# A change to a kernel

A Trainium2 kernel in raw Bass. Each change is traced through the code before it is run; then its result is given, and at the end why.

## The inputs

From the reference program:

~~~python
D_MODEL = 1024
BATCH = 1
SEQ = 256
DEPTH = 2
GRID_W = 64
CTX_LEN = 256
N_MIXERS = 3
Q_BLOCK = 128
ROPE_THETA = 10000.0
NORM_EPS = 1e-6
N_MOD = 6
MLA_HEADS = 8
MLA_Q_LORA = 512
MLA_KV_LORA = 256
MLA_NOPE = 128
MLA_ROPE = 64
MLA_V = 128
CONV_WIDTH = 3
CONV_DIM = D_MODEL
GQA_HEADS = 16
GQA_KV_HEADS = 8
GQA_HEAD_DIM = 128
MOE_GROUPS = 4
MOE_EXPERTS_PER_GROUP = 8
MOE_EXPERTS = MOE_GROUPS * MOE_EXPERTS_PER_GROUP
MOE_TOP_K = 2
MOE_FF = 512
MOE_BLOCK = 128
HEAD_DIM = 64
ATTN_Q_HEADS = D_MODEL // (2 * HEAD_DIM)
ATTN_KV_HEADS = max(1, ATTN_Q_HEADS // 4)
RET_HEADS = D_MODEL // (2 * HEAD_DIM)
ATTN_WIDTH = ATTN_Q_HEADS * HEAD_DIM
KV_WIDTH = ATTN_KV_HEADS * HEAD_DIM
RET_WIDTH = RET_HEADS * HEAD_DIM
MIX_WIDTH = ATTN_WIDTH + RET_WIDTH
IN_WIDTH = ATTN_WIDTH + 2 * KV_WIDTH + 4 * RET_WIDTH
WINDOW = 128
ATTN_BLOCK = 128
RET_CHUNK = 128
RET_THETA = 10000.0
D_FF = ((8 * D_MODEL // 3 + 127) // 128) * 128
LN_EPS = 1e-5
GN_EPS = 1e-6
def setup_inputs(seed=0):
    out = dict(first_inputs(seed))
    for name, value in second_inputs(seed + 1).items():
        if name != "x":
            out[name + "_2"] = value
    return out
def setup_inputs(seed=0):
    import zlib
    import numpy as np
    out = dict(_drawn_inputs(seed))
    spreads = {}
    factors = {'mla_g_q': 8.0,
     'mla_g_kv': 6.688,
     'moe_b_group': 12.473,
     'attn_sinks_2': 37.618,
     'norm_ffn_g': 3.768,
     'moe_b_expert': 6.032}
    for name, (base, spread) in spreads.items():
        noise = np.random.default_rng([zlib.crc32(name.encode()), seed]).standard_normal(out[name].shape)
        drawn = base * np.exp(spread * noise) if base else spread * noise
        out[name] = __import__('jax').numpy.asarray(drawn.astype(out[name].dtype))
    for name, factor in factors.items():
        out[name] = (out[name] * factor).astype(out[name].dtype)
    return out
~~~

## The kernel

This version passes the check below. Parts that the changes do not touch are left out, as marked.

~~~python
from contextlib import ExitStack
import concourse.bass as bass
import numpy as np
from concourse import mybir
F32 = mybir.dt.float32
F32R = mybir.dt.float32r
I32 = mybir.dt.int32
BF16 = mybir.dt.bfloat16
ACT = mybir.ActivationFunctionType
ALU = mybir.AluOpType
X = mybir.AxisListType.X
P = 128
D = 1024
KD = D // P
TL = 256
TA = 512
NORM_EPS = 1e-6
HEADS = 8
# ... lines 19 to 23 left out
GROUPS, PER_GROUP = 4, 8
EXPERTS = GROUPS * PER_GROUP
FF = 512
FT = FF // P
CAP = P // 4
HALF_FF = FF // 2
# ... lines 30 to 34 left out
ALPHA = (2 * LAYERS) ** 0.25
LN_EPS, GN_EPS = 1e-5, 1e-6
MASKED = -1e30
# ... lines 38 to 52 stand in the diff
    f = np.float32
    ident = np.eye(P, dtype=f)
    ones = np.ones((P, P), f)
    before = np.triu(np.ones((P, P), f), 1)
# ... lines 57 to 59 left out
    half = (np.arange(P)[:, None] // CAP - 2).astype(f)
    base = np.concatenate([ident, ones, before, iota, place, half], axis=1)
# ... lines 62 to 68 left out
    turn = np.zeros((P, P), f)
# ... lines 70 to 73 left out
    mla = np.concatenate([cos, sin, turn], axis=1)
# ... lines 75 to 112 left out
class Signal:
    def __init__(self, sem, base=0, per_turn=0):
        self.sem, self.base, self.n, self.per_turn = sem, base, base, per_turn
class Lane:
    def __init__(self, eng, line, spare):
        self.eng, self.line, self.spare, self.turn, self.last = eng, line, spare, None, None
# ... lines 119 to 123 left out
    def inc(self, ins, signal=None):
# ... lines 125 to 127 left out
        self.last = (signal, signal.n - signal.base)
    def join(self):
        self.wait(*self.last)
    def settle(self):
        self.eng.sem_inc(self.spare.sem, 1)
def program(nc, xT, vec, base_c, mla_c, mix_c, w, out):
    ctx = ExitStack()
    with ctx:
        used_bytes = [FIRST_BYTE]
        def place(name, shape, dt, at):
            return nc.alloc_sbuf_tensor_at(name, shape, dt, offset=at)
        def sb(name, shape, dt=F32):
            at = used_bytes[0]
            used_bytes[0] += (4 * int(np.prod(shape[1:])) + 31) // 32 * 32
            return place(name, shape, dt, at)
        def sig(name, per_turn=0):
            return Signal(ctx.enter_context(nc.semaphore(name)), 0, per_turn)
        reused = {}
        def shared(name, count, turns=0):
            if name not in reused:
                reused[name] = [ctx.enter_context(nc.semaphore(name)), 0]
            sem, base = reused[name]
            reused[name][1] += count
# ... lines 151 to 156 stand in the diff
        VECS = sb("VECS", [P, VEC_WIDTH])
        BASE = sb("BASE", [P, 4 * P + 13])
        RS = sb("RS", [P, 2, TA])
        MOD = [sb(f"MOD{l}", [P, 48, 2]) for l in range(2)]
        GAIN = [sb(f"GAIN{l}", [P, 2, KD, 2]) for l in range(2)]
        ARENA_W = 17496
        EXTRA_AT = ARENA_W - EXTRA * SLOT
        arena_at = used_bytes[0]
        arena = sb("arena", [P, ARENA_W])
        ps = ctx.enter_context(nc.psum_tensor("ps", [P, 8, 512], F32))
        IDENT, ONES, BEFORE, IOTA = (BASE[:, i * P:(i + 1) * P] for i in range(4))
        PLACE = BASE[:, 4 * P:4 * P + 12].rearrange("p (c t) -> p c t", c=3)
# ... lines 169 to 176 stand in the diff
                assert used[0] <= ARENA_W, (used[0], ARENA_W)
                return arena[:, at:at + width]
            take.used = lambda: used[0]
            return take
        const_in = sig("const_in")
        x_in = sig("x_in")
# ... lines 183 to 189 stand in the diff
        loads, frees, arrivals, place_of, before = [], [], [], [], []
        second_stack = []
        def slot(n):
            at = place_of[n]
            if at < RING:
# ... lines 195 to 205 stand in the diff
            dst = slot(n)[:, 0:width]
            if len(shape) == 2:
                dst = dst.rearrange("p (k n) -> p k n", k=shape[0])
            elif len(shape) == 3:
                dst = dst.rearrange("p (k a n) -> p k a n", k=shape[0], a=shape[1])
            parts = [(dst, src)] if len(shape) == 2 else [(dst[:, :, a, :], src[:, :, a, :]) for a in range(shape[1])]
            loads.append(parts)
            slot_in[at].n += 16 * len(parts)
            arrivals.append(slot_in[at].n)
            signal, value, turn = (*freed_by, 0)[:3]
            frees.append((signal.sem, signal.base + signal.per_turn * turn + value))
            return n
        def columns(weight, c0, c1):
            return weight[:, c0:c1].rearrange("(k p) n -> p k n", p=P)
        def slot_ready(L, n, later=0):
            L.wait(slot_in[place_of[n]], arrivals[n] + later * slot_in[place_of[n]].per_turn)
        PER_LAYER_STAGES = 6
        counters = {"pe": 0, "act": 0, "dve": 0}
        def begin(L, name):
            s = counters[name]
            if s:
                value = 3 * s
                if L.turn is not None:
                    value = L.turn * (3 * PER_LAYER_STAGES) + value
                L.eng.wait_ge(stages_done.sem, value)
                if L.turn is not None:
                    L.settle()
        def end(L, name):
            if L.last:
                L.join()
            L.eng.sem_inc(stages_done.sem, 1)
# ... lines 237 to 247 left out
        class Opening:
            SLOTS = 4
            def __init__(self):
                self.cond = sig("mod_cond")
                self.rows = sig("mod_rows")
                self.rows_kept = sig("mod_rows_kept")
                self.turned = sig("mod_turned")
                self.sq_act = shared("norm_sq_act", 4)
                self.sq_dve = shared("norm_sq_dve", 4)
                self.sums = shared("norm_sums", 1)
                self.var = shared("norm_var", 1)
                self.std = shared("norm_std", 1)
                self.scaled = shared("norm_scaled", 8)
                self.gains = sig("open_gains")
                self.done_lat = sig("open_done_lat")
                self.done_ctx = sig("open_done_ctx")
                self.conds = sig("open_conds")
                self.first = len(loads)
                for s in range(self.SLOTS):
                    plan(columns(w["w_mod"][0], 512 * s, 512 * (s + 1)), (KD, 512), (self.rows, s + 1), s)
# ... lines 268 to 351 left out
        def make_gain(L, l, which):
            g = vcol("norm_ffn" if which else "norm_mix", KD, KD * l).unsqueeze(2).to_broadcast([P, KD, 2])
            at = KD * (3 * which + 1)
            return L.eng.scalar_tensor_tensor(out=GAIN[l][:, which], in0=MOD[l][:, at:at + KD, :], scalar=1.0, in1=g,
                                              op0=ALU.add, op1=ALU.mult)
        class LaterMods:
# ... lines 358 to 360 left out
            def __init__(self):
                self.summed = sig("later_summed")
                self.turned = sig("later_turned")
                self.rows = sig("later_rows")
                self.rows_kept = sig("later_rows_kept")
                self.rows_turned = sig("later_rows_turned")
                self.slots = []
            def plan(self, *places):
                for at in places:
                    i = len(self.slots)
                    l, s = self.SLOTS[i]
                    if i in self.STREAMED:
                        freed_by = (self.rows, self.STREAMED.index(i) + 1)
                    else:
                        freed_by = (self.summed, KD * (self.SUMMED.index(i) + 1))
                    self.slots.append(plan(columns(w["w_mod"][l], 512 * s, 512 * (s + 1)), (KD, 512), freed_by, at))
# ... lines 377 to 401 left out
            def keep_rows(self, L, j):
                L.eng.wait_ge(self.rows.sem, j + 1)
                if j:
                    L.eng.wait_ge(self.rows_turned.sem, j)
# ... lines 406 to 411 left out
            def pieces(self, i, rows):
                l, s = self.SLOTS[i]
                return [(TL + 2 * (4 * s + t - 16 if l == 0 else 32 + 4 * s + t), rows[:, t * P:(t + 1) * P]) for t in range(4)]
        class EarlyLayerNorm:
            FIRST = 4
            def __init__(self, i):
                self.i = i
                self.split = stream_split(i + 1, 1)
                self.centre = shared("ln_centre", 1, 2)
                self.ready = shared("ln_sums_ready", 3, 2)
                self.kept = shared("ln_kept", 3, 2)
                self.less_mean = shared("ln_less_mean", KD, 2)
                self.mean = shared("ln_mean", 1, 3)
                self.centred = shared("ln_centred", KD, 3)
                self.squares = shared("norm_sq_act", KD, 3)
                self.sums = shared("norm_sums", 1, 3)
                self.var = shared("norm_var", 1, 3)
                self.std = shared("norm_std", 1, 3)
                self.scaled = shared("norm_scaled", KD, 3)
                self.done = shared("norm_done", KD, 3)
# ... lines 432 to 514 left out
        def stream_split(use, per_turn):
            return [Signal(s.sem, KD * use, 3 * KD * per_turn) for s in (x_high, x_split)]
# ... lines 517 to 522 left out
        class Norm:
            def __init__(self, name, l, which, tokens):
                self.l, self.which, self.T = l, which, tokens
                plain = which == 2
                self.split = stream_split(0, 0)
                self.squares = shared("norm_sq_act", KD)
                self.partial = shared("norm_partial", 1 if name in ("norm1", "norm3") else 0)
                self.sums = shared("norm_sums", 1)
                self.var = shared("norm_var", 1)
                self.std = shared("norm_std", 1)
                self.scaled = shared("norm_scaled", KD)
                self.done = shared("norm_done", 0 if plain else KD * tokens // TL)
# ... lines 535 to 630 left out
        class LayerNorm:
            def __init__(self, i):
                self.i = i
                self.banks = (2, 3)
                self.split = stream_split(i + 1, 1)
                self.mean = shared("ln_mean", 1, 3)
                self.centred = shared("ln_centred", KD, 3)
                self.squares = shared("norm_sq_act", KD, 3)
                self.sums = shared("norm_sums", 1, 3)
                self.var = shared("norm_var", 1, 3)
                self.std = shared("norm_std", 1, 3)
                self.scaled = shared("norm_scaled", KD, 3)
                self.done = shared("norm_done", KD, 3)
# ... lines 644 to 657 left out
            def act(self, L):
# ... lines 659 to 663 left out
                L.inc(L.eng.activation(RS[:, 0, 0:TL], RS[:, 0, 0:TL], ACT.Sqrt), self.std)
                for k in range(KD):
                    L.wait(self.scaled, k + 1)
                    L.inc(L.eng.activation(XT[:, k, 0:TL], XT[:, k, 0:TL], ACT.Identity,
                                           bias=LNP[:, (2 * self.i + 1) * KD + k:(2 * self.i + 1) * KD + k + 1]), self.done)
                    if k:
                        stream_high(L, self.done, k - 1, self.split)
                stream_high(L, self.done, KD - 1, self.split)
                end(L, "act")
            def dve(self, L):
# ... lines 674 to 676 left out
                if self.next:
                    stage, later = self.next
                    stage.split_weights(L, UNITS - 1, later)
                L.wait(self.sums, 1)
                L.inc(L.eng.tensor_scalar(RS[:, 0, 0:TL], ps[:, self.banks[1], 0:TL], LN_EPS / ALPHA ** 2, None, ALU.add), self.var)
                L.wait(self.std, 1)
                L.inc(L.eng.reciprocal(RS[:, 0, 0:TL], RS[:, 0, 0:TL]))
                L.join()
                for k in range(KD):
                    L.inc(L.eng.scalar_tensor_tensor(out=XT[:, k, 0:TL], in0=LN_TILES[:, k, 0:TL],
                                                     scalar=LNP[:, 2 * self.i * KD + k:2 * self.i * KD + k + 1],
                                                     in1=RS[:, 0, 0:TL], op0=ALU.mult, op1=ALU.mult), self.scaled)
                    if k >= 2:
                        stream_low(L, k - 2, self.split)
                for k in (KD - 2, KD - 1):
# ... lines 692 to 713 stand in the diff
        OT = A
        COS, SIN, TURN = MLAC[:, 0:TL], MLAC[:, TL:2 * TL], MLAC[:, 2 * TL:2 * TL + P]
        MAXS, NEG, DEN, RDEN = ([SMALL[:, 4 * i + 2 * b:4 * i + 2 * b + 2] for b in range(2)] for i in range(4))
        class Mla:
            PAIRS, UNITS_Q = 4, 8
            def __init__(self, later):
# ... lines 720 to 739 left out
                self.outs_copied = shared("outs_kept", 8)
# ... lines 741 to 758 left out
            def pe(self, L):
                pe, later = L.eng, self.later
                pe.wait_ge(mla_in.sem, 16)
                def squares_sum(first, count, bank, width):
                    for c in range(count):
                        L.eng.wait_ge(self.squares.sem, first + c + 1)
# ... lines 765 to 868 left out
                def outputs(u):
                    if u:
                        L.eng.wait_ge(self.outs_copied.sem, u)
# ... lines 872 to 889 left out
                def later_rows(u):
                    if u:
                        L.eng.wait_ge(self.outs_copied.sem, u)
# ... lines 893 to 900 left out
                for u in range(self.UNITS_Q):
# ... lines 902 to 904 left out
                    if u % 2 == 0:
                        if p + 1 < self.PAIRS:
                            queries(p + 1)
                        else:
                            L.eng.wait_ge(self.q_ready.sem, self.PAIRS)
                            L.eng.wait_ge(self.outs_copied.sem, 6)
# ... lines 911 to 921 left out
                L.eng.wait_ge(self.outs_copied.sem, self.UNITS_Q)
# ... lines 923 to 1011 left out
            def dve(self, L):
# ... lines 1013 to 1015 left out
                def square_latents(i):
                    for c in range(2, 6) if i else range(2):
                        L.eng.wait_ge(self.copied.sem, c + 1 if c < 2 else c + 3)
                        src = CKV[:, c, :] if c < 2 else CQ[:, c - 2, :]
# ... lines 1020 to 1077 left out
                done = 58
# ... lines 1079 to 1093 left out
                L.eng.wait_ge(self.outs_copied.sem, self.UNITS_Q)
# ... lines 1095 to 1098 left out
                for m in range(KD):
# ... lines 1100 to 1103 left out
                    if m:
                        norms[1].dve_add_square(L, m - 1)
                    last = min(done + 3, total)
                    later.steps(L, done, last)
                    done = last
                later.steps(L, done, total)
                end(L, "dve")
            def second_layer(self, L):
# ... lines 1112 to 1114 left out
                for which in range(2):
                    L.inc(make_gain(L, 1, which))
        def gated_tile(L, l, which, tokens, ready, value, bank, m, signal):
            L.wait(ready, value)
            for c in range(tokens // TL):
                xs = XT[:, m, c * TL:(c + 1) * TL]
                L.inc(L.eng.scalar_tensor_tensor(out=xs, in0=ps[:, bank, c * TL:(c + 1) * TL],
# ... lines 1122 to 1128 stand in the diff
                self.logits = shared("moe_logits", 1)
                self.logits_kept = shared("moe_logits_kept", 1)
                self.rows_turned = shared("moe_rows_turned", NT)
# ... lines 1132 to 1139 left out
                self.places = shared("moe_places", 2 * NT)
                self.table = shared("moe_table", 1)
                self.table_kept = shared("moe_table_kept", 1)
# ... lines 1143 to 1145 left out
                self.next_norm = norms[2 * l + 2]
                self.picks = sig(f"moe{l}_picks")
                self.matched = sig(f"moe{l}_matched")
                self.shifted = sig(f"moe{l}_shifted")
                self.picked = sig(f"moe{l}_picked")
                self.picked_kept = sig(f"moe{l}_picked_kept")
                self.block_turned = sig(f"moe{l}_block_turned")
                self.x_kept = sig(f"moe{l}_x_kept")
                self.hidden = sig(f"moe{l}_hidden")
                self.gated = sig(f"moe{l}_gated")
                self.multiplied = sig(f"moe{l}_multiplied")
                self.hidden_turned = sig(f"moe{l}_hidden_turned")
                self.h_kept = sig(f"moe{l}_h_kept")
                self.down = sig(f"moe{l}_down")
                self.y_kept = sig(f"moe{l}_y_kept")
# ... lines 1161 to 1179 stand in the diff
                self.GW, self.GS = tiles(1), tiles(1)
                self.TMP = tiles(EXPERTS)
                self.EL, self.EB, self.ES, self.CE = (tiles(PER_GROUP) for _ in range(4))
                self.OE = [tiles(PER_GROUP) for _ in range(2)]
                self.WT = [tiles(1) for _ in range(2)]
                self.WS = tiles(1)
                self.O32S = take(2 * NT * EXPERTS).rearrange("p (c t e) -> p c t e", c=2, t=NT)
                self.BOTH = tiles(EXPERTS)
                self.RANK, self.QUOT, self.BLK = (take(2 * NT) for _ in range(3))
# ... lines 1189 to 1218 stand in the diff
                return ps[:, (1, 4, 5, 6)[k // 2], k % 2 * TL:(k % 2 + 1) * TL]
            def lane_rows(self, q):
                return slice(q * CAP, (q + 1) * CAP)
            def pe(self, L):
                pe, NT, NB = L.eng, self.NT, self.NB
                router = vcol("router", KD * 36, self.l * KD * 36).rearrange("p (k n) -> p k n", k=KD)
                for k in range(KD):
                    L.wait(self.norm.done, (k + 1) * self.T // TL)
# ... lines 1227 to 1230 left out
                for t in range(NT):
# ... lines 1232 to 1236 left out
                    L.inc(mm, self.rows_turned)
# ... lines 1238 to 1244 left out
                for t in range(NT):
                    mm = pe.matmul(ps[0:EXPERTS, 6, 0:2], self.BOTH[:, t, :], ONES[:, 0:2], start=t == 0, stop=t == NT - 1)
# ... lines 1247 to 1270 left out
                for t in range(NT):
                    for c in range(2):
                        L.wait(self.places, 2 * t + c + 1)
# ... lines 1274 to 1286 left out
                def expert(turn, a):
                    gate, up, down = (self.weights(a, i) for i in range(3))
                    lo, hi = self.range_of(pe, turn, a)
                    for which in range(2):
                        self.arrived(pe, turn, a, which)
                    with pe.Fori(lo, hi) as b:
                        pe.wait_ge(self.x_kept.sem, b + 1)
                        pe.sem_inc(spare.sem, 1)
# ... lines 1295 to 1299 left out
                        mm.then_inc(self.hidden.sem, 1)
                        pe.wait_ge(self.picks.sem, b + 2)
                        pe.sem_inc(spare.sem, 1)
                        pick_block()
                        pe.wait_ge(self.y_kept.sem, b + 1)
                        pe.sem_inc(spare.sem, 1)
                        pe.wait_ge(self.combine_made.sem, b + 1)
                        pe.sem_inc(spare.sem, 1)
                        combine()
                        pe.wait_ge(self.multiplied.sem, b + 1)
                        pe.sem_inc(spare.sem, 1)
# ... lines 1311 to 1315 left out
                        pe.sem_inc(spare.sem, 1)
# ... lines 1317 to 1319 left out
                        pe.sem_inc(spare.sem, 1)
# ... lines 1321 to 1324 left out
                        mm.then_inc(self.down.sem, 1)
# ... lines 1326 to 1331 left out
                blocks = self.count_of(pe)
                pe.wait_ge(self.y_kept.sem, blocks + 1)
                pe.sem_inc(spare.sem, 1)
                pe.wait_ge(self.combine_made.sem, blocks + 1)
                pe.sem_inc(spare.sem, 1)
# ... lines 1337 to 1344 left out
            def act(self, L):
                act, NT = L.eng, self.NT
                begin(L, "act")
                def store_rows(t):
                    L.wait(self.rows_turned, t + 1)
# ... lines 1350 to 1361 left out
                def keep_picked():
                    act.copy(self.XG, ps[:, 3, TL:TA]).then_inc(self.picked_kept.sem, 1)
                def keep_tokens():
                    act.copy(self.XB, ps[:, 3, 0:KD * CAP]).then_inc(self.x_kept.sem, 1)
# ... lines 1366 to 1370 left out
                def expert(turn, a):
                    lo, hi = self.range_of(act, turn, a)
                    with act.Fori(lo, hi) as b:
                        act.wait_ge(self.hidden.sem, b + 1)
                        act.activation(self.SG[2 * CAP:P], ps[0:2 * CAP, 0, 0:HALF_FF], ACT.Silu).then_inc(self.gated.sem, 1)
                        act.wait_ge(self.picked.sem, b + 2)
                        keep_picked()
                        act.wait_ge(self.block_turned.sem, b + 2)
# ... lines 1379 to 1398 stand in the diff
                    self.next_norm.act_square(L, k)
                end(L, "act")
            def dve(self, L):
                v, NT, NB = L.eng, self.NT, self.NB
# ... lines 1403 to 1472 left out
                v.sem_inc(self.counts_kept.sem, 1)
# ... lines 1474 to 1527 left out
                def expert(turn, a):
                    lo, hi = self.range_of(v, turn, a)
                    with v.Fori(lo, hi) as b:
                        v.wait_ge(self.gated.sem, b + 1)
                        v.tensor_tensor(self.H[0:2 * CAP], self.SG[2 * CAP:P], ps[2 * CAP:P, 0, 0:HALF_FF], ALU.mult)\
                         .then_inc(self.multiplied.sem, 1)
                        v.wait_ge(self.hidden_turned.sem, b + 1)
                        turned = ps[0:2 * CAP, 2, 0:2 * FT * CAP].rearrange("p (c h t) -> p h c t", c=FT, h=2)
                        for h in range(2):
                            v.tensor_copy(self.HB[h * 2 * CAP:(h + 1) * 2 * CAP], turned[:, h]).then_inc(self.h_kept.sem, 1)
                        v.tensor_copy(self.COLUMNS, self.TAB[:, :, bass.ds(b, 1)].rearrange("p c o -> p (c o)"))\
                         .then_inc(self.columns_kept.sem, 1)
                        v.wait_ge(self.columns_kept.sem, b + 1)
                        v.tensor_scalar(self.COMBINE, self.TOKEN, self.COLUMNS[:, 1:2], self.COLUMNS[:, 0:1],
                                        ALU.is_equal, ALU.mult).then_inc(self.combine_made.sem, 1)
                        v.wait_ge(self.shifted.sem, b + 1)
                        match().then_inc(self.matched.sem, 1)
                        v.wait_ge(self.picked.sem, b + 2)
                        v.sem_inc(spare.sem, 1)
                        v.wait_ge(self.matched.sem, b + 1)
                        pick_matched().then_inc(self.picks.sem, 1)
                        shift().then_inc(self.shifted.sem, 1)
# ... lines 1550 to 1562 left out
            def pool(self, L):
                g, NT = L.eng, self.NT
                L.wait(self.logits_kept, 1)
                g.memset(self.YS, 0.0).then_inc(self.y_kept.sem, 1)
                g.memset(self.COMBINE, 0.0).then_inc(self.combine_made.sem, 1)
        take = carver()
# ... lines 1569 to 1575 left out
        assert conv_at + 4 * (2 * UNITS * UNIT + 2 * KD * TL) <= arena_at + 4 * ARENA_W
        CONV_BS = place("CONV_BS", [P, 2, KD, TL], F32R, A_at)
        class Conv:
            def __init__(self):
                self.tiles = sig("conv_tiles")
                self.kept = sig("conv_kept")
                self.gate_in = sig("conv_gate_in")
                self.y_added = sig("conv_y_added")
                self.w_high = shared("split_high", 4 * KD)
                self.w_split = shared("split_ready", 4 * KD)
                self.x_high = sig("conv_x_high")
                self.x_split = sig("conv_x_split")
                win = w["conv_w_in"][0]
# ... lines 1589 to 1595 stand in the diff
            def parts(self, i):
                return [CONV_WS[:, j, i % UNITS, :].rearrange("p (k n) -> p k n", k=KD) for j in range(2)]
            def round_stream(self, L, k):
                L.wait(norms[2].done, k + 1)
# ... lines 1600 to 1603 left out
            def round_weights(self, L, i):
                if i % 4 == 0:
                    slot_ready(L, self.slots[i // 4])
# ... lines 1607 to 1609 left out
            def split_weights(self, L, i):
                L.wait(self.w_high, i + 1)
                high_part, low_part = self.parts(i)
                L.inc(L.eng.tensor_tensor(low_part, self.unit(i), high(high_part), ALU.subtract), self.w_split)
            def pe(self, L):
                pe = L.eng
                for i in range(4 * KD):
                    L.wait(self.w_split, i + 1)
# ... lines 1618 to 1701 left out
        take = carver()
# ... lines 1703 to 1720 left out
        YS = place("YS", [P, KD, 2, TL], F32R, ys_at)
# ... lines 1722 to 1738 left out
        class Ffn:
            def __init__(self, ln, use, gu, dn):
                self.ln, self.gu, self.dn = ln, gu, dn
                self.w_high = shared("split_high", FFN_UNITS)
                self.w_split = shared("split_ready", FFN_UNITS)
                self.w_used = shared("split_used", FFN_UNITS)
                for signal in (self.w_high, self.w_split, self.w_used):
                    signal.per_turn = SPLITS_PER_LAYER
                self.x_split = stream_split(2 * use, 1)[1]
                self.low_kept = shared("ffn_low_kept", 2 * FFT, 2)
                self.summed = shared("ffn_summed", FFT, 2)
                self.silu = shared("ffn_silu", FFT, 2)
                self.y_low_kept = shared("ffn_y_low_kept", KD - 1, 2)
                self.hidden = shared("ffn_hidden", FFT, 2)
                self.h_high = shared("ffn_h_high", FFT, 2)
                self.h_split = shared("ffn_h_split", FFT, 2)
                self.y_added = shared("ffn_y_added", KD, 2)
            def plan(self, l):
                gu = w[self.gu][l].rearrange("(k p) (a n) -> p k a n", p=P, a=2)
                first = len(loads)
                for s in range(FFT // 2):
                    plan(gu[:, :, :, 2 * P * s:2 * P * (s + 1)], (KD, 2, 2 * P), (self.w_split, 4 * s + 4, l))
                for m in range(KD):
                    plan(columns(w[self.dn][l], P * m, P * (m + 1)), (FFT, P), (self.w_split, 2 * FFT + 3 * m + 3, l))
                if l == 0:
                    self.first = first
# ... lines 1765 to 1780 left out
            def round_weights(self, L, u, later=0):
                n, source, _ = self.unit(u)
# ... lines 1783 to 1789 left out
            def pe(self, L):
                def products(u, bank, moving):
                    L.wait(self.w_split, u + 1)
# ... lines 1793 to 1808 left out
                for f in range(FFT):
                    if f >= 2:
                        L.wait(self.hidden, f - 1)
# ... lines 1812 to 1821 left out
            def act(self, L):
# ... lines 1823 to 1826 left out
                def round_hidden(f):
                    L.wait(self.hidden, f + 1)
# ... lines 1829 to 1832 left out
                for f in range(FFT):
                    round_weights(UNITS + 2 * f)
                    if f >= 2:
                        L.wait(self.hidden, f - 1)
# ... lines 1837 to 1923 left out
        class Mixer:
            ROTATED = ([("ka", 0)] + [("qa", t) for t in range(4)] + [("qr", t) for t in range(4)] + [("kr", t) for t in range(4)])
            VALUE_STEP, GATE_STEP, STEPS = 13, 17, 21
            PAIRS = 4
            def __init__(self, ln):
# ... lines 1929 to 1964 left out
            def plan(self, l):
                first = len(loads)
                win = w["w_in_2"][l]
                for c0, c1, freed in ((0, 512, (self.w_split, 4, l)), (512, 768, (self.values, 2, l)),
                                      (768, 1280, (self.w_split, 8, l)), (1280, 1792, (self.w_split, 12, l)),
                                      (1792, 2304, (self.w_split, 16, l)), (2304, 2816, (self.w_split, 20, l))):
                    plan(columns(win, c0, c1), (KD, c1 - c0), freed)
                for i in range(4):
                    plan(columns(w["w_out_2"][l], 256 * i, 256 * (i + 1)), (KD, 256), (self.w_split, B_UNIT + i + 1, l))
                if l == 0:
                    self.first = first
# ... lines 1976 to 2016 left out
            def pe(self, L):
                pe = L.eng
                def products(u, out_ap, x_ready=None):
                    L.wait(self.w_split, u + 1)
# ... lines 2021 to 2051 left out
                def retention_values(q):
# ... lines 2053 to 2055 left out
                    L.wait(self.w_split, u + 1)
# ... lines 2057 to 2166 left out
                def y_products(m, k, last=False):
                    i, first = m // 2, k // 4 * 4
# ... lines 2169 to 2175 left out
                def window_half(i):
                    L.wait(self.w_split, Y_UNIT + i + 1)
# ... lines 2178 to 2204 left out
                for k in (4, 5):
                    L.wait(self.y_split, k + 1)
                    for m in range(KD):
                        L.wait(self.w_split, B_UNIT + m // 2 + 1)
# ... lines 2209 to 2223 left out
            def act(self, L):
# ... lines 2225 to 2253 left out
                for i in range(self.STEPS):
# ... lines 2255 to 2268 left out
                    if i == 5:
                        L.wait(self.values, 2)
                        L.inc(act.copy(VA, ps[:, 5:7, 0:P]), self.values_kept)
                        act.sem_inc(self.values_kept.sem, 1)
# ... lines 2273 to 2445 left out
        opening = Opening()
        norms = [None, Norm("norm1", 0, 1, TL), Norm("norm2", 1, 0, TL), Norm("norm3", 1, 1, TL), Norm("norm4", 1, 2, TL)]
# ... lines 2448 to 2456 stand in the diff
        ffns = [Ffn(lns[0], 0, "ffn1_w_gu_2", "ffn1_w_down_2")]
        mixer = Mixer(lns[1])
        ffns.append(Ffn(lns[2], 1, "ffn2_w_gu_2", "ffn2_w_down_2"))
        ffns[0].next = lns[0].next = (mixer, 0)
        lns[1].next = (ffns[1], 0)
        ffns[1].next = lns[2].next = (ffns[0], 1)
        for l in range(LAYERS):
            before_layer = [s.n for s in slot_in]
            ffns[0].plan(l)
            mixer.plan(l)
            ffns[1].plan(l)
            for s, count in zip(slot_in, before_layer):
                s.per_turn = s.n - count
        assert (len(loads) - layer_first) % (RING_2 * LAYERS) == 0
        gu = w["ffn1_w_gu_2"][0].rearrange("(k p) (a n) -> p k a n", p=P, a=2)
        plan(gu[:, :, :, 0:2 * P], (KD, 2, 2 * P), (ffns[0].w_split, 4, LAYERS))
        first_stack = [opening, mla, norms[1], moes[0], norms[2], conv, norms[3], moes[1], norms[4]]
        layer = [ffns[0], lns[0], mixer, lns[1], ffns[1], lns[2]]
        assert len(layer) == PER_LAYER_STAGES
        block = ctx.enter_context(nc.Block())
        @block.sync
        def _(sp):
            sp.dma_start(VECS[:, :], vec).then_inc(const_in.sem, 16)
            sp.dma_start(BASE[:, :], base_c).then_inc(const_in.sem, 16)
            sp.dma_start(XT[:, :, :], xT).then_inc(x_in.sem, 16)
            sp.dma_start(MLAC, mla_c).then_inc(mla_in.sem, 16)
            def load(n):
                if before[n] is not None and frees[before[n]][1]:
                    sp.wait_ge(*frees[before[n]])
                for dst, src in loads[n]:
# ... lines 2487 to 2518 stand in the diff
        @block.gpsimd
        def _(pool):
            L = Lane(pool, line["pool"], spare)
            for m in moes:
                m.pool(L)
            with pool.Fori(0, LAYERS) as l:
# ... lines 2525 to 2528 left out
        def _(act):
            L = Lane(act, line["act"], spare)
            act.wait_ge(const_in.sem, 32)
            end(L, "act")
            for s in first_stack:
                s.act(L)
            L.eng.wait_ge(stages_done.sem, 3 * counters["act"])
            act.dma_start(MIXC, mix_c).then_inc(mix_in.sem, 16)
            L.line, L.last = loop_line["act"], None
            with act.Fori(0, LAYERS) as l:
# ... lines 2539 to 2541 left out
            assert loop_line["act"].n == ACT_PER_LAYER, loop_line["act"].n
        @block.tensor
        def _(pe):
            L = Lane(pe, line["pe"], spare)
            pe.sem_inc(ffns[0].w_used.sem, UNITS)
# ... lines 2547 to 2554 left out
        def _(dve):
# ... lines 2556 to 2562 left out
            with dve.Fori(0, LAYERS) as l:
                L.turn = l
                dve.wait_ge(stages_done.sem, l * (3 * PER_LAYER_STAGES) + 3 * counters["dve"])
# ... lines 2566 to 2572 left out
            assert loop_line["dve"].n == DVE_PER_LAYER, loop_line["dve"].n
WEIGHTS = ["w_mod", "mla_w_dq", "mla_w_uq", "mla_w_dkv", "mla_w_ukv", "mla_w_o", "conv_w_in", "conv_w_out",
           "moe_w_gate", "moe_w_up", "moe_w_down", "w_in_2", "w_out_2",
           "ffn1_w_gu_2", "ffn1_w_down_2", "ffn2_w_gu_2", "ffn2_w_down_2"]
def lay_out(inputs):
# ... lines 2578 to 2584 left out
    tokens = np.concatenate([a["x"][0], a["ctx"][0]], axis=0)
    xT = np.ascontiguousarray(tokens.T.reshape(KD, P, TA).transpose(1, 0, 2))
    cond = np.stack([a["c"][0], a["c_ctx"]], axis=1).reshape(KD, P, 2).transpose(1, 0, 2).reshape(P, -1)
    ln = np.stack([a[f"ln{i}_{s}_2"] for i in (1, 2, 3) for s in "gb"], axis=1)
    router = np.concatenate([a["moe_w_group"], a["moe_w_expert"]], axis=2).reshape(2, KD, P, 36)
    parts = {
        "cond": cond, "b_mod": features(a["b_mod"]), "norm_mix": features(a["norm_mix_g"]),
        "norm_ffn": features(a["norm_ffn_g"]), "final": features(a["final_norm_g"]), "g_q": features(a["mla_g_q"]),
        "g_kv": features(a["mla_g_kv"]), "conv": features(a["conv_w"][0]), "ln": features(ln),
# ... lines 2594 to 2596 left out
    }
    return xT, np.ascontiguousarray(np.concatenate([parts[name] for name in VEC], axis=1))
# ... lines 2599 to 2605 stand in the diff
        return nc.dram_tensor(name, arrays[name].shape, mybir.dt.from_np(arrays[name].dtype), kind="ExternalInput").ap()
    xT, vec = lay_out(inputs)
# ... lines 2608 to 2615 left out
    return np.ascontiguousarray(got.transpose(2, 1, 0).reshape(1, TL, D))
~~~

## The check

Each version is built for the chip and then run in the instruction-level simulator with its race detector on. The run must end, and the outputs must be finite and agree with the reference within bounds. A version can fail by a data race, a semaphore race, a deadlock, NaN or inf, wrong values, a read of memory that it has not written, or a refusal by the build. The simulator fills memory that was never written with NaN and refuses most reads of bytes that still belong to an earlier tile.

## Change 1, to the kernel above

~~~diff
--- before.py
+++ after.py
@@ -38,15 +38,18 @@
 RING = 6
 SLOT = 4096
 RING_2 = 4
-EXTRA = 3
-AHEAD, DOWN_AHEAD = 4, 2
+EXTRA = 4
+AHEAD = 4
 A_PLACE = RING + EXTRA
+SPARE_PLACE = A_PLACE + 1
+RING_2_ORDER = (1, 3, 2, 0)
+SCRATCH = 256
 UNIT = 1024
 UNITS = (RING - RING_2) * SLOT // (2 * UNIT)
 MIXER_UNITS = 4 * 5 + KD
 CONV_AHEAD = 2
 FFN_UNITS = 2 * FFT + KD * 3
-FIRST_BYTE = 16640
+FIRST_BYTE = SCRATCH + 256
 def blocks_of(tokens):
     return EXPERTS + 2 * tokens // (CAP + 1) + 2
 def shape_constants():
@@ -151,6 +154,7 @@
             return Signal(sem, base, count * turns)
         ring_at = used_bytes[0]
         ring = sb("ring", [P, RING, SLOT])
+        SPARE = sb("SPARE", [P, SLOT])
         XT = sb("XT", [P, KD, TA])
         A_at = used_bytes[0]
         A = sb("A", [P, KD, TA])
@@ -169,8 +173,8 @@
         HALF_ROW = BASE[:, 4 * P + 12:4 * P + 13]
         def vcol(name, width, shift=0):
             return VECS[:, VEC[name] + shift:VEC[name] + shift + width]
-        def carver():
-            used = [0]
+        def carver(first=0):
+            used = [first]
             def take(width):
                 at = used[0]
                 used[0] += width
@@ -183,7 +187,7 @@
         mla_in = sig("mla_in")
         mix_in = sig("mix_in")
         stages_done = sig("stages_done")
-        slot_in = [sig(f"slot_in{i}") for i in range(A_PLACE + 1)]
+        slot_in = [sig(f"slot_in{i}") for i in range(SPARE_PLACE + 1)]
         spare = sig("spare")
         line = {e: sig(f"line_{e}") for e in ("pe", "act", "dve", "pool")}
         loop_line = {"act": sig("loop_line_act", ACT_PER_LAYER), "dve": sig("loop_line_dve", DVE_PER_LAYER)}
@@ -195,11 +199,13 @@
                 return ring[:, at, :]
             if at == A_PLACE:
                 return A[:, :, :].rearrange("p k n -> p (k n)")
+            if at == SPARE_PLACE:
+                return SPARE[:, :]
             return arena[:, EXTRA_AT + (at - RING) * SLOT:EXTRA_AT + (at - RING + 1) * SLOT]
         def plan(src, shape, freed_by, at=None):
             n = len(loads)
             if at is None:
-                at = (n - second_stack[0]) % RING_2 if second_stack else n % RING
+                at = RING_2_ORDER[(n - second_stack[0]) % RING_2]
             before.append(max((i for i in range(n) if place_of[i] == at), default=None))
             place_of.append(at)
             width = int(np.prod(shape))
@@ -692,22 +698,24 @@
                     stream_low(L, k, self.split)
                 end(L, "dve")
         take = carver()
-        KT = take(HEADS * TA).rearrange("p (h t) -> p h t", h=HEADS)
-        V = take(4 * D).rearrange("p (t c) -> p t c", t=4)
-        CKV = take(2 * TA).rearrange("p (c t) -> p c t", c=2)
-        after_latents = take(2 * TA)
-        CQ = take(4 * TL).rearrange("p (c t) -> p c t", c=4)
-        KPE = take(TA)
-        QRAW, T1, QR = (take(TL) for _ in range(3))
-        QN = take(2 * TL).rearrange("p (j t) -> p j t", j=2)
-        PTL = [take(4 * P).rearrange("p (k t) -> p k t", k=4) for _ in range(2)]
         ACC = [take(TA) for _ in range(3)]
         STREAM_ROWS = take(TA)
         COND = take(KD * 32).rearrange("p (k n) -> p k n", k=KD)
         MLAC = take(2 * TL + P)
         CONDS = take(KD)
         SMALL = take(16)
-        PL = [arena[:, 8 * TA + 4 * D + i * 2 * TA:8 * TA + 4 * D + (i + 1) * 2 * TA].rearrange("p (j n) -> p j n", j=2) for i in range(2)]
+        PTL = [take(4 * P).rearrange("p (k t) -> p k t", k=4) for _ in range(2)]
+        CQ = take(4 * TL).rearrange("p (c t) -> p c t", c=4)
+        KT = take(HEADS * TA).rearrange("p (h t) -> p h t", h=HEADS)
+        V = take(4 * D).rearrange("p (t c) -> p t c", t=4)
+        latents_at = take.used()
+        CKV = take(2 * TA).rearrange("p (c t) -> p c t", c=2)
+        after_latents = take(2 * TA)
+        assert latents_at - HEADS * TA - 4 * D <= EXTRA_AT + SLOT
+        KPE = take(TA)
+        QRAW, T1, QR = (take(TL) for _ in range(3))
+        QN = take(2 * TL).rearrange("p (j t) -> p j t", j=2)
+        PL = [arena[:, latents_at + i * 2 * TA:latents_at + (i + 1) * 2 * TA].rearrange("p (j n) -> p j n", j=2) for i in range(2)]
         SQ = [after_latents[:, 0:TA], after_latents[:, TA:2 * TA]]
         SQ += [PTL[0][:, 0:2].rearrange("p a b -> p (a b)"), PTL[0][:, 2:4].rearrange("p a b -> p (a b)"),
                PTL[1][:, 0:2].rearrange("p a b -> p (a b)"), PTL[1][:, 2:4].rearrange("p a b -> p (a b)")]
@@ -1122,7 +1130,7 @@
                                                  scalar=MOD[l][:, 3 * KD * which + 2 * KD + m, c:c + 1], in1=xs,
                                                  op0=ALU.mult, op1=ALU.add), signal)
         class Moe:
-            def __init__(self, l, tokens, norm):
+            def __init__(self, l, tokens, norm, order):
                 self.l, self.T, self.NT, self.norm = l, tokens, tokens // P, norm
                 self.NB = blocks_of(tokens)
                 NT = self.NT
@@ -1161,19 +1169,29 @@
                 self.combine_made = sig(f"moe{l}_combine_made")
                 self.columns_kept = sig(f"moe{l}_columns_kept")
                 self.first = len(loads)
-                near = [(self.first + i) % RING for i in range(RING)]
-                far = [RING + i for i in range(EXTRA)] + [A_PLACE]
-                places = {"moe_w_gate": (near[0], near[3], far[0], far[2]), "moe_w_up": (near[1], near[4], far[1], far[3]),
-                          "moe_w_down": (near[2], near[5])}
+                assert len(order) == len(set(order)) == 3 * AHEAD
                 for e in range(EXPERTS):
                     done = (self.down, 0) if e < EXPERTS - 1 else (self.combined, 2)
-                    for name in ("moe_w_gate", "moe_w_up", "moe_w_down"):
-                        plan(self.rows_of(w[name][l][e]), (1, SLOT), done, places[name][e % len(places[name])])
+                    for j, name in enumerate(("moe_w_gate", "moe_w_up", "moe_w_down")):
+                        plan(self.rows_of(w[name][l][e]), (1, SLOT), done, order[3 * (e % AHEAD) + j])
                 NT, NB = self.NT, self.NB
-                take = carver()
+                keep = carver()
+                self.YS = keep(D // 4)
+                self.COMBINE = keep(TL)
+                self.MATCH = keep(2 * NT * CAP).rearrange("p (c t a) -> p c t a", c=2, t=NT)
+                self.PICK = keep(NT * CAP).rearrange("p (t a) -> p t a", t=NT)
+                self.HB = keep(FT * CAP).rearrange("p (c t) -> p c t", c=FT)
+                self.TAB = keep(2 * NB).rearrange("p (c b) -> p c b", c=2)
+                self.FIRSTI = keep(EXPERTS + 1).bitcast(I32)
+                self.AT = keep(2 * NT)
+                self.COLUMNS = keep(2)
+                assert keep.used() <= EXTRA_AT, keep.used()
+                self.TOKEN, self.XG = RS[:, 0, 0:TL], RS[:, 0, TL:TA]
+                self.XB, self.SG = RS[:, 1, 0:KD * CAP], RS[:, 1, TL:TA]
+                self.H = self.SG
+                take = carver(EXTRA_AT)
                 def tiles(n):
                     return take(NT * n).rearrange("p (t n) -> p t n", t=NT)
-                self.TOKEN, self.COLUMNS = take(TL), take(2)
                 self.LOG = tiles(36)
                 self.M1, self.M2 = tiles(1), tiles(1)
                 self.GP, self.GB, self.CG, self.OG = (tiles(GROUPS) for _ in range(4))
@@ -1189,30 +1207,18 @@
                 self.OVER = take(2 * NT * EXPERTS)
                 self.CNT, self.NBLK = take(P), take(P)
                 self.FIRST = take(EXPERTS + 1)
-                self.FIRSTI = take(EXPERTS + 1).bitcast(I32)
                 self.AT_PLACE = [[take(P) for _ in range(2)] for _ in range(NT)]
                 self.AT_BLOCK = [[take(2 * NB).rearrange("p (c b) -> p c b", c=2) for _ in range(2)] for _ in range(NT)]
-                self.TAB = take(2 * NB).rearrange("p (c b) -> p c b", c=2)
-                self.YS = take(D // 4)
                 self.LIMITS = take(TL // CAP - 1)
-                self.AT = take(2 * NT)
-                self.MATCH = take(2 * NT * CAP).rearrange("p (c t a) -> p c t a", c=2, t=NT)
-                self.PICK = take(NT * CAP).rearrange("p (t a) -> p t a", t=NT)
-                self.XG = take(D // 4)
-                self.SG, self.H = take(HALF_FF), take(HALF_FF)
-                self.XB = take(KD * CAP)
-                self.HB = take(FT * CAP).rearrange("p (c t) -> p c t", c=FT)
-                self.COMBINE = take(TL)
+                assert take.used() <= EXTRA_AT + SLOT, take.used()
                 self.ROWS = [XT[:, 4 * t:4 * t + 4, TL:TA] for t in range(NT)]
-                assert take.used() <= EXTRA_AT, take.used()
             def rows_of(self, weight):
                 return weight.rearrange("(o p c) n -> p o (c n)", o=1, p=P)
             def weights(self, a, which):
                 return slot(self.first + 3 * a + which).rearrange("p (c n) -> p c n", c=FT if which == 2 else KD)
             def arrived(self, eng, turn, a, which):
                 n = self.first + 3 * a + which
-                per_turn = 16 * (AHEAD // DOWN_AHEAD if which == 2 else 1)
-                eng.wait_ge(slot_in[place_of[n]].sem, turn * per_turn + arrivals[n])
+                eng.wait_ge(slot_in[place_of[n]].sem, turn * 16 + arrivals[n])
                 eng.sem_inc(spare.sem, 1)
             ADDED = tuple(range(KD))
             def combined_tile(self, k):
@@ -1379,20 +1385,9 @@
                         keep_tokens()
                         act.wait_ge(self.down.sem, b + 1)
                         act.copy(self.YS, ps[:, 7, 0:D // 4]).then_inc(self.y_kept.sem, 1)
-                    return hi
-                def load_down(turn, a, blocks):
-                    act.wait_ge(self.down.sem, blocks)
-                    act.sem_inc(spare.sem, 1)
-                    at = self.first + 3 * a + 2
-                    src = w["moe_w_down"][self.l][bass.ds(turn * AHEAD + (a + DOWN_AHEAD), 1)].rearrange("o (p c) n -> p o (c n)", p=P)
-                    act.dma_start(loads[at][0][0], src).then_inc(slot_in[place_of[at]].sem, 16)
-                with act.Fori(0, EXPERTS // AHEAD - 1) as turn:
+                with act.Fori(0, EXPERTS // AHEAD) as turn:
                     for a in range(AHEAD):
-                        load_down(turn, a, expert(turn, a))
-                for a in range(AHEAD):
-                    blocks = expert(EXPERTS // AHEAD - 1, a)
-                    if a < AHEAD - DOWN_AHEAD:
-                        load_down(EXPERTS // AHEAD - 1, a, blocks)
+                        expert(turn, a)
                 L.last = None
                 for i, k in enumerate(self.ADDED):
                     L.wait(self.x_added, i + 1)
@@ -1589,7 +1584,8 @@
                 pieces = [columns(win, part * D + half * 512, part * D + half * 512 + 512)
                           for half in range(2) for part in (1, 2, 0)]
                 pieces += [columns(w["conv_w_out"][0], 512 * i, 512 * (i + 1)) for i in range(2)]
-                self.slots = [plan(piece, (KD, 512), (self.w_split, 4 * i + 4)) for i, piece in enumerate(pieces)]
+                self.slots = [plan(piece, (KD, 512), (self.w_split, 4 * i + 4), at)
+                              for i, (piece, at) in enumerate(zip(pieces, (SPARE_PLACE, 0, 1, 3, 5, 2, 4, 0)))]
                 self.y_first = 3 * KD
             def unit(self, i):
                 return slot(self.slots[i // 4]).rearrange("p (k n) -> p k n", k=KD)[:, :, i % 4 * P:(i % 4 + 1) * P]
@@ -2448,9 +2444,10 @@
         later = LaterMods()
         mla = Mla(later)
         moes = [None, None]
-        moes[0] = Moe(0, TL, norms[1])
+        late = [RING + i for i in range(1, EXTRA)]
+        moes[0] = Moe(0, TL, norms[1], (SPARE_PLACE, *late, 0, 1, 3, 5, 2, 4, A_PLACE, RING))
         conv = Conv()
-        moes[1] = Moe(1, TL, norms[3])
+        moes[1] = Moe(1, TL, norms[3], (SPARE_PLACE, 1, 3, 5, 2, 4, 0, *late, A_PLACE, RING))
         layer_first = len(loads)
         second_stack.append(layer_first)
         lns = [EarlyLayerNorm(0), LayerNorm(1), EarlyLayerNorm(2)]
@@ -2487,32 +2484,46 @@
                     sp.dma_start(dst, src).then_inc(slot_in[place_of[n]].sem, 16)
             n = 0
             while n < len(loads):
-                moe = next((m for m in moes if m.first == n - RING), None)
+                moe = next((m for m in moes if m.first == n), None)
                 if moe is None:
                     load(n)
                     n += 1
                     continue
-                sp.wait_ge(stages_done.sem, 3 * (1 + first_stack.index(moe.norm)))
-                for e, j in ((2, 0), (2, 1), (3, 0)):
-                    load(moe.first + 3 * e + j)
-                sp.wait_ge(moe.rows_turned.sem, moe.rows_turned.base + moe.NT)
-                load(moe.first + 3 * 3 + 1)
-                sp.wait_ge(moe.ranges.sem, moe.ranges.base + 1)
+                for n in range(moe.first, moe.first + 3 * AHEAD):
+                    if place_of[n] == late[0]:
+                        if moe is moes[0]:
+                            sp.wait_ge(mla.outs_copied.sem, mla.outs_copied.base + mla.UNITS_Q)
+                        else:
+                            sp.wait_ge(stages_done.sem, 3 * (1 + first_stack.index(moe.norm)))
+                    if place_of[n] == A_PLACE:
+                        sp.wait_ge(moe.rows_turned.sem, moe.rows_turned.base + moe.NT)
+                    if place_of[n] == RING:
+                        sp.wait_ge(moe.table_kept.sem, moe.table_kept.base + 1)
+                    load(n)
                 def blocks_through(e):
                     return sp.value_load(moe.FIRSTI[0:1, bass.ds(e + 1, 1)], min_val=1, max_val=moe.NB - 2)
                 def load_expert(turn, a):
                     e = turn * AHEAD + a
-                    sp.wait_ge(moe.hidden.sem, blocks_through(e))
-                    for j, name in enumerate(("moe_w_gate", "moe_w_up")):
+                    blocks = blocks_through(e)
+                    sp.wait_ge(moe.hidden.sem, blocks)
+                    for j, name in enumerate(("moe_w_gate", "moe_w_up", "moe_w_down")):
+                        if j == 2:
+                            sp.wait_ge(moe.down.sem, blocks)
+                            sp.sem_inc(spare.sem, 1)
                         at = moe.first + 3 * a + j
                         src = w[name][moe.l][bass.ds(e + AHEAD, 1)].rearrange("o (p c) n -> p o (c n)", p=P)
                         sp.dma_start(loads[at][0][0], src).then_inc(slot_in[place_of[at]].sem, 16)
                 with sp.Fori(0, EXPERTS // AHEAD - 1) as turn:
                     for a in range(AHEAD):
                         load_expert(turn, a)
-                sp.wait_ge(moe.down.sem, blocks_through(EXPERTS - 2))
-                sp.sem_inc(spare.sem, 1)
                 n = moe.first + 3 * EXPERTS
+                last_blocks = [(e, blocks_through(e)) for e in range(EXPERTS - AHEAD, EXPERTS - 1)]
+                for e, blocks in last_blocks:
+                    sp.wait_ge(moe.down.sem, blocks)
+                    sp.sem_inc(spare.sem, 1)
+                    while (before[n] - moe.first) // 3 == e:
+                        load(n)
+                        n += 1
             sp.wait_ge(stages_done.sem, 3 * (len(first_stack) + 1 + LAYERS * len(layer)))
             sp.dma_start(out, XT[:, :, 0:TL]).then_inc(const_in.sem, 16)
             sp.wait_ge(const_in.sem, 48)
@@ -2599,7 +2610,7 @@
 def kernel(**inputs):
     import concourse.bacc as bacc
     from concourse.bass_utils import run_bass_kernel_spmd as run
-    nc = bacc.Bacc("TRN2", target_bir_lowering=False, num_devices=1)
+    nc = bacc.Bacc("TRN2", target_bir_lowering=False, num_devices=1, dynamic_dma_scratch_size=SCRATCH)
     arrays = {}
     def given(name, a):
         arrays[name] = np.ascontiguousarray(a)
~~~

### Trace

1. The diff in order.
   - Constants: `EXTRA` 3→4, `DOWN_AHEAD` gone, `SPARE_PLACE`, `RING_2_ORDER`, `SCRATCH`; `FIRST_BYTE` 16640→512.
   - A 16 KiB `SPARE` tile; `carver(first)`; `slot_in` has 12 entries; `slot` knows `SPARE_PLACE`; the default place in `plan` changes.
   - The MLA carve is reordered.
   - Moe: explicit `order`; a kept low region; `TOKEN`, `XG`, `XB`, `SG` in `RS`; `H = self.SG`; routing scratch at `EXTRA_AT`; one arrival per turn.
   - ACT no longer loads down weights; SP loads all three.
   - Conv gets explicit places; Moe construction gets orders; the SP prologue and tail change; the builder's scratch size is 256.

2. Space. Words: ring 6*4096, `XT` 4096, `A` 4096. In bytes the old sum of the printed allocations without `VECS` is 16640 + 98304 + 32768 + 2112 + 4096 + 768 + 256 + 69984 = 224928. The new one is 224928 - 16128 + 16384 = 225184. The limit of 229376 leaves at most 4192 bytes, or 1048 words, for `VECS` and the allocations not printed. Router 576, b_mod 96, ln about 96, norms 40, cond 16, conv 24, gains 6 and biases about 72 give about 926 words, plus a few small entries. It fits unless unprinted entries exceed about 120 words. The old version allowed only 64 words more.

3. Does shrinking the DMA scratch hurt? The Trainium skill's SBUF page ties that carveout to SWDGE rings, and its DMA page says HWDGE has no SBUF descriptor ring. Every printed DMA is on `sp` or `act`; the printed pool code has only memsets. The pool loop body is left out. Nothing printed needs the ring.

4. MLA carve. `ACC` 0–1536, `STREAM_ROWS` to 2048, `COND` 2304, `MLAC` 2944, `CONDS` 2952, `SMALL` 2968, `PTL` 3992, `CQ` 5016, `KT` 9112, `V` 13208 = `latents_at`, latents to 15256, `KPE` 15768, three tiles to 16536, `QN` 17048 ≤ 17496. The assert is 13208 - 8192 = 5016 ≤ `EXTRA_AT + SLOT` = 1112 + 4096 = 5208. `PL` moves to `latents_at` consistently, so the sizes hold.

5. Early loads. Places 7, 8, 9 span words 5208–17496 and are now written after `mla.outs_copied` reaches 8, while MLA's output projection still runs. What is live there? `KT`, `V`, `PL`, `QN` and `KPE` feed attention, which ends with the eighth copy; the projection reads `OT = A` and ring weights. The `later` work uses `ACC`, `STREAM_ROWS` and `COND`, all below 5208. `norms[1].dve_add_square` runs there, and its buffer is left out. `norm_partial` exists for `norm1` and `norm3` only, and `A` is busy as `OT` in its first `TL` columns. No printed line puts it in the arena's upper part. This remains the first open point.

6. Moe sizes, NT=2, NB=32+15+2=49. Kept: 256+256+128+64+128+98+33+4+2 = 969 ≤ 1112. The scratch from 1112 has about 1850 words, with `AT_PLACE` 512, `AT_BLOCK` 392 and `CNT`/`NBLK` 256 the largest. It ends near 3000, below 5208. Both asserts hold.

7. `RS` is [P, 2, 512]: `TOKEN` and `XG` fill row 0, `XB` (8*32=256) and `SG` (256) row 1, with no overlap. The norm's use of `RS` ends before ACT writes `XG`, `XB`, `SG`, since `begin(L, "act")` waits for three engines' ends. The DVE first needs `TOKEN` inside Moe, after its own norm work. At the end, `next_norm.act_square` follows `x_added`, which follows the last combine. The last `TOKEN`, `XG` and `XB` reads feed that chain.

8. Does `H = self.SG` clash? ACT writes `SG[2*CAP:P]`, partitions 64–127; the DVE writes `H[0:2 * CAP]`, 0–63. The next block's Silu cannot touch bytes PE reads through `H[0:64]`. The DVE's operands keep their start partitions.

9. Places, moe0: (11, 7, 8, 9, 0, 1, 3, 5, 2, 4, 10, 6), twelve distinct. Each receives eight loads, +16 per turn, so `turn * 16 + arrivals[n]` is exact on turns 0, 3 and 7. `slot(self.first + 3 * a + which)` matches, since `order[3 * (e % AHEAD) + j]` repeats every four experts.

10. SP steady loop. Turn 0, a=0: `hidden` ≥ blocks through expert 0, then gate and up of expert 4; `down` ≥ blocks, then down of expert 4. Turn 6, a=3: e=27 loads expert 31. Experts e+1 to e+3 are resident while SP waits, so no cycle forms. ACT's `Fori(0, 8)` now covers all 32 experts, and the removed waits served only the removed DMA.

11. SP tail, moe0. Conv places (11, 0, 1, 3, 5, 2, 4, 0): at e=28 place 11 loads; at e=29 places 0 and 1; at e=30 places 3, 5, 2. Place 4's predecessor is expert 31, so it goes through `load`, waiting `combined` ≥ 2. The last conv load at place 0 waits on `w_split` 8. In moe1, e=28 frees places 1 and 3, e=29 place 2, e=30 place 0, matching `RING_2_ORDER`. The next `before` gives 32 and stops. Inner `load` has `down` value 0 and skips its wait, but the explicit `down` wait has passed.

12. Moe1 prologue: places 1, 3, 5, 2, 4, 0 wait on `w_split` 12, 16, 20, 24, 28, 32 in rising order; 7 waits for norm3's stage, 10 for `rows_turned`, 6 for `table_kept`. The per-layer second-stack count is 19+10+19=48, divisible by four, so rotated places repeat. The MLA `plan` calls are left out; a call without `at` would now index an empty `second_stack`, but conv alone was changed, and Opening passes `s`.

13. `ranges` is no longer waited on by SP. `FIRSTI` comes from `FIRST`, which block numbers and thus `AT_BLOCK` need, and the table product precedes `table_kept`. The copy's exact position is left out. The VectorE queue is strict FIFO by the skill's tensor-engine page, though FIFO issue alone proves no landing; the semaphore chain to `table_kept` must supply it.

14. Place 6 overwrites the routing scratch after `table_kept`. Loop operands `TAB`, `AT`, `COLUMNS`, `FIRSTI`, `MATCH`, `PICK`, `HB`, `YS`, `COMBINE` are all in the kept region. A late DVE read of `RANK` or `LIMITS` would race; those lines are left out. The pool memsets of `YS` and `COMBINE` at words 0–512 wait for `logits_kept`, after MLA's `ACC` is dead.

15. `last_blocks` reads `FIRSTI` before waiting on `down`, and SP issues conv's first load only afterwards, so conv's product-driven arena writes follow those reads.

16. Forecast. No certain fault follows from a printed line. The riskiest new access is place 6's load over the routing scratch, closed as far as printed by `sp.wait_ge(moe.table_kept.sem, ...)` and the kept carve. Next is the early load over MLA's arena, closed by the `outs_copied` wait. If it fails, a race there is the likeliest form.

Verdict before the run: it passes the check (chance of passing: 72 in 100).

### Result

The version passed the check. It also gave the right result on a Trainium2 chip.

## Why change 1 passed

A near version failed with a data race:

~~~text
RaceCondition: Single-core race (core 0)
WRITE(arena_60) without proper synchronization with prior op READ(CONV_WS_64) which is PE instruction #3849, but this WRITE is only synchronized with PE instructions through #3847. The current op is SDMA packets on HWDGE queue of SP (qSPDynamicHW) engines 0,1,2,3,4,5,6,7,8,9,10,11,12,13,14,15 (#146 on engine 0).
Prior Instruction I-5876 :  PE Matmult out=[dt.float32@ps_set+2048:[[4096, 128], [1, 256]]] in=[dt.float32r@CONV_BS_66_set+2048:[[4096, 128], [1, 256]], dt.float32r@CONV_WS_64_set:[[8192, 128], [1, 128]]] start_tensor_calc=False stop_tensor_calc=False tile_size=(128, 128) tile_position=(0, 0) 
[cut]
~~~

From that version to this one:

~~~diff
--- before.py
+++ after.py
@@ -2495,5 +2495,5 @@
                             sp.wait_ge(mla.outs_copied.sem, mla.outs_copied.base + mla.UNITS_Q)
                         else:
-                            sp.wait_ge(stages_done.sem, 3 * (1 + first_stack.index(conv)))
+                            sp.wait_ge(stages_done.sem, 3 * (1 + first_stack.index(moe.norm)))
                     if place_of[n] == A_PLACE:
                         sp.wait_ge(moe.rows_turned.sem, moe.rows_turned.base + moe.NT)
~~~

The easiest place to break is the first load of `moes[1]` into the upper arena, at `late[0]`, place 7. That place starts at word 1112 + 4096 = 5208. Conv's split weights and second buffer need 8192 + 4096 = 12288 words, so the assert on `conv_at` lets them start no later than word 5208. The upper arena is thus conv's memory until PE has finished.

The ring loads just before it wait for `w_split`, up to 32. That shows a weight was split, not that PE has read the result. The printed line `sp.wait_ge(stages_done.sem, 3 * (1 + first_stack.index(moe.norm)))` supplies the rest. `norm3` has index 6, so the value is 21: the opening `end` plus six stages, three engines each, hence conv ended on all of them. `end` joins the lane before it increments.

The near version used `first_stack.index(conv)`, index 5, value 18, which is reached when conv may begin. Its message names exactly this pair: an SP queue write to `arena_60` against PE instruction #3849 reading `CONV_WS_64`, with PE ordered only through #3847. That the load is the one at place 7 is likely, since the message prints no place. The rule, that this DMA write needs a wait covering every earlier PE read of its bytes, comes from the message; the counts come from the code.

The trace in hindsight. The forecast was right. No step decided it alone: step 12 reached the deciding wait and passed over it. Its words "7 waits for norm3's stage" are false if taken as that stage's end: the value is 21, met when conv ends, while the end of `norm3` would be 24. The trace never tested conv's `CONV_WS` against place 7, and step 16 ranked place 6 and the `outs_copied` wait higher.

Steps 3, 5, 13 and 14 rested on left-out lines (pool loop, norm buffer, `FIRSTI` copy, late DVE reads), and step 2 estimated `VECS`. The build and race check settle these for the simulator. The correct chip result shows no harm from the smaller scratch there.

To carry over. When a prefetch is moved onto scratch of an earlier stage, turn its `stages_done` value into the stage it proves finished, and check that this covers the last PE read, because a wait on `w_split` proves that the weights were split, not that PE has read the result.
